# A change to a kernel

A Trainium2 kernel in raw Bass. Each change is traced through the code before it is run; then its result is given, and at the end why.

## The inputs

From the reference program:

~~~python
D_MODEL = 1024
BATCH = 1
SEQ = 512
DEPTH = 2
N_A_LAYERS = DEPTH // 2
N_B_LAYERS = DEPTH - N_A_LAYERS
EXPAND = 2
D_A = EXPAND * D_MODEL
POOL_WINDOWS = (2, 4, 8, 16)
N_POOL_GROUPS = len(POOL_WINDOWS)
POOL_GW = D_A // N_POOL_GROUPS
ATTN_PAIRS = ((128, 1), (512, 4), (2048, 16))
N_GROUPS = len(ATTN_PAIRS)
N_HEADS = 16
HEAD_DIM = D_MODEL // N_HEADS
D_B = N_HEADS * HEAD_DIM
BLK = 128
DN_ALPHA = (2 * DEPTH) ** 0.25
DN_BETA = (8 * DEPTH) ** -0.25
LN_EPS = 1e-5
NEG_INF = -1e30
DEPTH_2 = 1
MIX_W = 1024
CONV_K = 3
CONV_GROUPS = 8
HEAD_DIM_2 = 64
N_KV = 4
HPG = N_HEADS // N_KV
KV_W = N_KV * HEAD_DIM_2
L_CMP = 32
STRIDE_CMP = 16
CMP_HIDDEN = 128
L_SEL = 64
N_SEL_BLOCKS = 16
WINDOW = 512
Q_BLOCK = 16
CHUNK = 128
GM_GROUPS = 8
GM_GW = MIX_W // GM_GROUPS
N_BRANCH = 3
EPS = 1e-6
NEG = -1e30
A_OFF = 0
A_COLS = 4 * MIX_W
B_OFF = A_OFF + A_COLS
B_COLS = 2 * MIX_W + 6 * KV_W + 3 * N_HEADS
C_OFF = B_OFF + B_COLS
C_COLS = 3 * MIX_W
G_OFF = C_OFF + C_COLS
def setup_inputs(seed=0):
    out = dict(first_inputs(seed))
    for name, value in second_inputs(seed + 1).items():
        if name != "x":
            out[name + "_2"] = value
    for name, value in third_inputs(seed + 2).items():
        if name != "x":
            out[name + "_3"] = value
    return out
def setup_inputs(seed=0):
    import zlib
    import numpy as np
    out = dict(_drawn_inputs(seed))
    spreads = {}
    factors = {'norm2_w_3': 3.184}
    for name, (base, spread) in spreads.items():
        noise = np.random.default_rng([zlib.crc32(name.encode()), seed]).standard_normal(out[name].shape)
        drawn = base * np.exp(spread * noise) if base else spread * noise
        out[name] = __import__('jax').numpy.asarray(drawn.astype(out[name].dtype))
    for name, factor in factors.items():
        out[name] = (out[name] * factor).astype(out[name].dtype)
    return out
~~~

## The kernel

This version passes the check below. Parts that the changes do not touch are left out, as marked.

~~~python
import math
import numpy as np
import concourse.bass as bass
from concourse import mybir
from contextlib import ExitStack
F32 = mybir.dt.float32
F32R = mybir.dt.float32r
ACT = mybir.ActivationFunctionType
ALU = mybir.AluOpType
AX = mybir.AxisListType
P = 128
S = 512
D = 1024
KT = D // P
# ... lines 15 to 18 left out
NH, HD, NG = 16, 64, 3
RING = 8
# ... lines 21 to 23 left out
FT = 22
WINDOWS = (2, 4, 8, 16)
# ... lines 26 to 32 stand in the diff
ROWS_TWO = 16
# ... lines 34 to 38 left out
KEPT_FIRST = 20
KEPT_TAIL = 4
# ... lines 41 to 51 left out
    at, out = 0, {}
# ... lines 53 to 95 left out
def build(nc, d, out_t):
# ... lines 97 to 99 left out
    with ctx:
# ... lines 101 to 114 left out
        def sem(name):
            phase_sems.append(nc.alloc_semaphore(name=name))
            return phase_sems[-1]
        def lasting(name):
            return ctx.enter_context(nc.semaphore(name))
        arena = sb("arena", ARENA * S)
# ... lines 121 to 127 left out
        ring = sb("ring", RING * 1024)
# ... lines 129 to 133 left out
        psum = ctx.enter_context(nc.psum_tensor("psum", [P, 8, S], F32))
# ... lines 135 to 150 left out
        w_in = [lasting(f"w_in{s}") for s in range(RING)]
        w_used = lasting("w_used")
# ... lines 153 to 155 left out
        NHI = 3
        HB = 78
        bk_free = [lasting(f"bk_free{b}") for b in range(8)]
        bk_uses = [0] * 8
        split_no, split_tiles = {}, {}
# ... lines 161 to 163 left out
        def bank_take(pe, b):
            if bk_uses[b]:
                pe.wait_ge(bk_free[b], bk_uses[b])
            bk_uses[b] += 1
# ... lines 168 to 189 left out
        def hi_part(t):
            return as_r(HB + 2 * (split_no[t] % NHI), 2)
        def lo_part(t):
            return ring_r[t % RING][:, 0:1024]
# ... lines 194 to 233 left out
        def three(out, w_hi, w_lo, a_hi, a_lo, start, stop):
            nc.tensor.matmul(out, w_hi, a_hi, start=start, stop=False)
            nc.tensor.matmul(out, w_hi, a_lo, start=False, stop=False)
            return nc.tensor.matmul(out, w_lo, a_hi, start=False, stop=stop)
# ... lines 238 to 537 left out
                def high(o):
                    act.wait_ge(p_raw, o + 1)
                    nc.scalar.activation(p_hi[o], pl[:, o], ACT.Copy).then_inc(p_hi_in, 1)
# ... lines 541 to 676 left out
            v_in = sem("v_in")
# ... lines 678 to 962 left out
                def high(p):
                    act.wait_ge(gate_done, p + 1)
                    nc.scalar.activation(o_hi[p], gated[:, p], ACT.Copy).then_inc(o_hi_in, 1)
# ... lines 966 to 1007 left out
        def hybrid_block(block, squared, summed_k, x_in, x_late_in, shifted):
# ... lines 1009 to 1785 left out
            def _(dve):
# ... lines 1787 to 1849 left out
                def low_m(m):
                    dve.wait_ge(mg_hi_in, m + 1)
                    nc.vector.tensor_tensor(mg_lo[m], mg[:, m], mg_hi[m].bitcast(F32),
                                            ALU.subtract).then_inc(mg_lo_in, 1)
# ... lines 1854 to 1879 left out
                def low_ctx(k):
                    dve.wait_ge(c_hi_in, k + 1)
                    nc.vector.tensor_tensor(ctx_lo[k], ctx_h[:, k], ctx_hi[k].bitcast(F32),
                                            ALU.subtract).then_inc(c_lo_in, 1)
# ... lines 1884 to 1911 left out
                def low_n(k):
                    dve.wait_ge(n_hi_in, k + 1)
                    nc.vector.tensor_tensor(n_lo[k], hn[:, k], n_hi[k].bitcast(F32), ALU.subtract).then_inc(n_lo_in, 1)
# ... lines 1915 to 1928 left out
        def recurrent_heads(block, hn, n_lo_in, kept_in):
# ... lines 1930 to 1932 left out
            H0 = T0 + len(mixed)
            END = H0 + 8 * KT
            heads_at.append(H0)
            to_split(T0, H0 - T0)
            n_hi, n_lo = singles(16, KT), singles(24, KT)
# ... lines 1938 to 1940 left out
# ... lines 1941 to 1947 stand in the diff
            sig_b0 = [tiles(t, 1)[:, 0] for t in (44, 48)]
            @block.sync
            def _(sp):
                sp.wait_ge(kept_in, 32 * KEPT)
                load_tiles(sp, T0 + RING, END - T0)
# ... lines 1953 to 1967 left out
            def _(pe):
                def key_turn(hd):
                    pe.wait_ge(ct_dec, hd + 1)
                    bank_take(pe, 6)
                    for t in range(2):
                        for c in range(2):
                            i = 2 * t + c
                            last = nc.tensor.transpose(psum[:, 6, i * P:(i + 1) * P],
                                                       kcd[hd % 2][:, t, c * P:(c + 1) * P], ident)
                    last.then_inc(ct_tr, 1)
                turns_after = {("c", 9): 0, ("c", 11): 1, ("v", 2): 2, ("c", 13): 3, ("v", 3): 4, ("c", 14): 5,
                               ("v", 5): 6, ("v", 6): 7}
                for job in mixed:
                    kind, i = job
                    t = at_x[job]
                    pe.wait_ge(w_split, split_no[t] + 1)
                    if kind == "c":
                        w_hi, w_lo = parts_of(t)
# ... lines 1986 to 1990 left out
                    else:
                        w_hi, w_lo = parts_of(t, S)
# ... lines 1993 to 2009 left out
            def _(act):
# ... lines 2011 to 2029 left out
                def keys(hd):
                    act.wait_ge(ct_tr, hd + 1)
                    nc.scalar.activation(gates_c[hd], psum[:, 6], ACT.Copy).then_inc(bk_free[6], 1)
                    act.drain().then_inc(ct_kt, 1)
# ... lines 2034 to 2047 left out
# ... lines 2048 to 2054 stand in the diff
                    pair = (2 * p, 2 * p + 1)
                    for hd in pair:
                        inputs(hd)
                    if p == 2:
                        keys(2)
                    for hd in pair:
# ... lines 2061 to 2079 left out
                act.drain().then_inc(v_in, 1)
            @block.vector
            def _(dve):
                for b in range(2):
                    nc.vector.memset(run_c[b][:, :, 0:1], 0.0)
                for p in range(KT // 2):
                    pair = (2 * p, 2 * p + 1)
# ... lines 2087 to 2103 left out
            q_s, g_s = tiles(44, 2), tiles(46, 2)
            k_s = [tiles(48 + 2 * t, 2) for t in range(2)]
            lf = tiles(52, 2)
            run = [tiles(54 + t, 1)[:, 0].rearrange("p (c n) -> p c n", n=CH) for t in range(2)]
            keyed = [tiles(56 + t, 1)[:, 0] for t in range(2)]
            qd, kd = tiles(58, 2), tiles(60, 2)
            lev = [tiles(62 + 2 * b, 2) for b in range(3)]
            sc = tiles(68, 2)
            o_r = tiles(70, 1)[:, 0]
# ... lines 2113 to 2119 stand in the diff
            e_end = small[:, 228:236]
# ... lines 2121 to 2123 left out
            q_exp, kd_done, qd_done = sem("gla_q_exp"), sem("gla_kd_done"), sem("gla_qd_done")
# ... lines 2125 to 2131 stand in the diff
            def _(pool):
                pool.wait_ge(sc_done, NS * KT - 1)
            PART = {"f": 0, "b": 1, "q": 2, "g": 3}
            FROM = {"f": 0, "b": 2, "q": 4, "g": 6}
            UPTO = {"f": 2, "b": 4, "q": 6, "g": 8}
            SEEDS = (4, 5, 0, 1, 2, 3, 6, 7)
            score_freed = {}
            def halves(ap, level):
                v = ap.rearrange("p (b h n) -> p b h n", h=2, n=1 << level)
                return v[:, :, 0], v[:, :, 1]
            def chunk(c):
                return slice(c * CH, (c + 1) * CH)
            def outputs(pe, hd):
                pe.wait_ge(spread, hd + 1)
# ... lines 2146 to 2158 left out
            def part_bank(hd, part):
                return 7 if part == "q" and hd else PART[part] % 2
# ... lines 2161 to 2164 left out
            def squares(act, hd):
                act.wait_ge(out_done, hd + 1)
                if hd:
                    act.wait_ge(head_done, hd)
                nc.scalar.activation(o_r, psum[:, 6], ACT.Square).then_inc(sq_done, 1)
# ... lines 2170 to 2173 left out
            def root_exp(act):
                act.drain()
                nc.scalar.activation(o_r, o_r, ACT.Exp, scale=-0.5).then_inc(rt_done, 1)
            def roots(act, hd):
                root_log(act, hd)
                root_exp(act)
            def head_out(dve, hd):
                dve.wait_ge(rt_done, hd + 1)
                dve.wait_ge(gate_in, hd + 1)
                nc.vector.scalar_tensor_tensor(yg[:, hd], psum[:, 6], pcol("gnorm_w"), o_r, ALU.mult,
                                               ALU.mult).then_inc(bk_free[6], 1)
                dve.drain()
# ... lines 2186 to 2220 stand in the diff
                    b = 2 + s % 2
                    pe.wait_ge(lev_done, s + 1)
                    bank_take(pe, b)
# ... lines 2224 to 2234 stand in the diff
                def key_turn(hd, t):
                    if t == 0:
                        pe.wait_ge(kd_done, hd + 1)
                    bank_take(pe, 4 + t)
                    for c in range(3):
                        last = nc.tensor.transpose(psum[:, 4 + t, chunk(c)], kd[:, t, chunk(c + t)], ident)
                    last.then_inc(tr_done, 1)
                def chunk_sums(hd, t):
                    pe.wait_ge(kt_done, 2 * hd + t + 1)
                    bank_take(pe, 4 + t)
                    for c in range(3):
                        last = nc.tensor.matmul(psum[:, 4 + t, chunk(c)], k_t[t][:, chunk(c)],
                                                vx[:, hd, chunk(c + t)], start=True, stop=True)
                    last.then_inc(kv_done, 1)
                def seed_state(n):
                    h, b = SEEDS[n], 6 + n % 2
                    pe.wait_ge(ct_kt, h + 1)
                    bank_take(pe, b)
                    for t in range(2):
                        for c in range(2):
                            last = nc.tensor.matmul(psum[:, b, t * P:(t + 1) * P],
# ... lines 2256 to 2285 stand in the diff
            def _(act):
                def gates(hd, part):
                    t = PART[part]
                    act.wait_ge(w_used, H0 + 8 * hd + UPTO[part])
# ... lines 2290 to 2292 left out
                    nc.scalar.activation(k_s[t][:, hd % 2], psum[:, t], ACT.Sigmoid,
                                         scale=-1.0).then_inc(bk_free[t], 1)
# ... lines 2295 to 2304 left out
                def query(hd):
                    b = part_bank(hd, "q")
                    act.wait_ge(w_used, H0 + 8 * hd + UPTO["q"])
                    nc.scalar.activation(q_s[:, hd % 2], psum[:, b], ACT.Copy).then_inc(bk_free[b], 1)
                    act.drain().then_inc(q_in, 1)
                def gate_silu(hd):
                    act.wait_ge(w_used, H0 + 8 * hd + UPTO["g"])
                    if hd >= 2:
                        act.wait_ge(head_done, hd - 1)
# ... lines 2314 to 2320 stand in the diff
                    if hd:
                        act.wait_ge(tr_done, 2 * hd)
                        act.wait_ge(st_done, 2 * hd)
                    rf = run[0]
                    nc.scalar.activation(kd[:, 1], keyed[1], ACT.Exp)
                    for c in range(4):
                        nc.scalar.activation(kd[:, 0, chunk(c)], keyed[0][:, chunk(c)], ACT.Exp, scale=-1.0,
# ... lines 2328 to 2330 left out
                def query_decays(hd):
# ... lines 2332 to 2335 left out
                    for c in range(4):
                        last = nc.scalar.activation(qd[:, 1, chunk(c)], rb[:, c], ACT.Exp, scale=-1.0,
                                                    bias=total_b[:, c:c + 1])
                    last.then_inc(q_exp, 1)
                def keys(hd, t):
                    act.wait_ge(tr_done, 2 * hd + t + 1)
                    if hd:
                        act.wait_ge(kv_done, 2 * (hd - 1) + t + 1)
# ... lines 2344 to 2351 stand in the diff
                    n = CH // w
                    for r in range(n):
                        at = slice((r ^ 1) * w, ((r ^ 1) + 1) * w)
                        p = slice(r * w, (r + 1) * w)
                        last = nc.scalar.activation(
                            sc[p, hd % 2].rearrange("p (c n) -> p c n", n=CH)[:, :, at],
# ... lines 2358 to 2369 stand in the diff
                    nc.scalar.activation(sig_b0[i], psum[:, 0], ACT.Sigmoid).then_inc(bk_free[0], 1)
                    act.drain().then_inc(b_in, 1)
                def high(k):
                    act.wait_ge(head_done, k + 1)
                    nc.scalar.activation(y_hi[k], yg[:, k], ACT.Copy).then_inc(y_hi_in, 1)
# ... lines 2375 to 2377 left out
                query(0)
# ... lines 2379 to 2428 stand in the diff
            def _(dve):
# ... lines 2430 to 2434 left out
                def clip(hd):
                    dve.wait_ge(front_in, hd + 1)
                    nc.vector.tensor_scalar(lf, lf, 1e-6, 1.0, ALU.max, ALU.min).then_inc(clipped, 1)
                def sums(hd):
# ... lines 2439 to 2450 left out
                    for t, op in ((0, ALU.subtract), (1, ALU.add)):
                        nc.vector.tensor_tensor(keyed[t], run[t].rearrange("p c n -> p (c n)"), keyed[t], op)
                    dve.drain().then_inc(summed, 1)
                def decayed_queries(hd):
                    dve.wait_ge(q_exp, hd + 1)
                    for t in range(2):
# ... lines 2457 to 2468 stand in the diff
                    shape = [P, S // (2 * w), w]
                    ref_f = f[:, :, 0, w - 1:w].to_broadcast(shape)
                    ref_b = b[:, :, 1, 0:1].to_broadcast(shape)
                    nc.vector.tensor_tensor(k_lo, ref_f, f_key, ALU.subtract)
                    nc.vector.tensor_tensor(q_hi, f[:, :, 1], ref_f, ALU.subtract)
# ... lines 2474 to 2503 stand in the diff
                        dve.wait_ge(out_done, hd)
                    for c in range(3):
# ... lines 2506 to 2511 left out
                        last = nc.vector.scalar_tensor_tensor(st[t][:, at], src, end, psum[:, 4 + t, chunk(at)],
# ... lines 2513 to 2515 left out
                        dve.drain()
# ... lines 2517 to 2522 stand in the diff
                seed_out(2)
                diff(0)
                diff(1)
                for n in range(3, KT):
                    seed_out(n)
# ... lines 2528 to 2567 stand in the diff
                           roots, head_out):
# ... lines 2569 to 2571 left out
            n_hi, n_lo = singles(16, KT), singles(24, KT)
# ... lines 2573 to 2596 left out
            B0 = T0 + KEPT_TAIL + len(order)
            O0 = B0 + KT
            U0 = O0 + KT
            D0 = U0 + 2 * FT
            END = D0 + FT
            to_split(T0 + 2 * KEPT_TAIL, END - T0 - 2 * KEPT_TAIL)
            bank, turn = {}, {0: 0, 3: 0}
            for job in order:
# ... lines 2605 to 2607 left out
# ... lines 2608 to 2614 stand in the diff
# ... lines 2615 to 2625 left out
# ... lines 2626 to 2639 stand in the diff
            @block.gpsimd
            def _(pool):
# ... lines 2642 to 2661 left out
                for i in range(KEPT_TAIL, len(order)):
                    halve_tiles(pool, at[order[i]], 1)
                    if i in side_at:
                        m, part = side_at[i]
# ... lines 2666 to 2713 left out
            def _(act):
# ... lines 2715 to 2740 left out
                def products(m):
# ... lines 2742 to 2744 left out
                    for i in range(SIDE):
                        t = TAPS - SIDE + i
                        last = nc.scalar.activation(side_parts[i], upad[m % 3][:, t:t + S], ACT.Copy,
                                                    scale=pcol("cv_w", 8 * t + m))
# ... lines 2749 to 2787 left out
            def _(dve):
# ... lines 2789 to 2854 left out
                def low_c(k):
                    dve.wait_ge(c_hi_in, k + 1)
                    nc.vector.tensor_tensor(c_lo[k], psum[:, (2, 5)[k % 2]], y_hi[k].bitcast(F32),
                                            ALU.subtract).then_inc(c_lo_in, 1)
# ... lines 2859 to 2861 left out
                nc.vector.tensor_tensor(psum[:, 7], psum[:, 7], sq[:, 0], ALU.subtract).then_inc(var_in, 1)
# ... lines 2863 to 2888 left out
            def _(pe):
# ... lines 2890 to 2892 left out
                for m in range(KT):
                    tile_columns(pe, O0 + m, m % 4, m_hi, m_lo, lo_sem=mg_lo_in if m == 0 else None)
# ... lines 2895 to 2901 left out
            def _(dve):
                def low(m):
                    dve.wait_ge(mg_hi_in, m + 1)
                    nc.vector.tensor_tensor(m_lo[m], mg[:, m], m_hi[m].bitcast(F32),
                                            ALU.subtract).then_inc(mg_lo_in, 1)
                for m in range(KT):
                    dve.wait_ge(w_used, B0 + (2 if m < 2 else m + 1))
# ... lines 2909 to 2920 left out
                for m in range(KT):
# ... lines 2922 to 2925 left out
                    dve.wait_ge(w_used, O0 + m + 1)
# ... lines 2927 to 2930 left out
                def low2(k):
                    dve.wait_ge(h_hi_in, k + 1)
                    nc.vector.scalar_tensor_tensor(h_lo[k], h2[:, k], mod[:, 24 + k, 0:1], h_hi[k].bitcast(F32),
                                                   ALU.add, ALU.subtract).then_inc(h_lo_in, 1)
# ... lines 2935 to 2941 left out
# ... lines 2942 to 2960 stand in the diff
                nc.scalar.activation(psum[:, 7], st2[:, 0], ACT.Exp, scale=-0.5).then_inc(root2, 1)
# ... lines 2962 to 2982 left out
            def _(act):
# ... lines 2984 to 2988 left out
                def high(f):
                    act.wait_ge(gt_raw, f + 1)
                    if f == 0:
                        act.wait_ge(w_used, U0)
                    nc.scalar.activation(t_hi[f], gt[:, f], ACT.Copy).then_inc(gt_hi_in, 1)
                for f in range(FT):
                    b = u_bank(f)
                    act.wait_ge(w_used, U0 + (2 if f == 0 else 2 * f + 1))
                    if f >= 3:
                        act.wait_ge(u_used, f - 2)
                    nc.scalar.activation(grid[f % 3][:, 1:GH + 1, 1:GW + 1],
# ... lines 3000 to 3011 stand in the diff
            @block.vector
            def _(dve):
# ... lines 3014 to 3029 left out
                def mul(f):
                    b = v_bank(f)
                    dve.wait_ge(w_used, U0 + 2 * f + 2)
# ... lines 3033 to 3035 left out
                def low(f):
                    dve.wait_ge(gt_hi_in, f + 1)
                    nc.vector.tensor_tensor(t_lo[f], gt[:, f], t_hi[f].bitcast(F32),
                                            ALU.subtract).then_inc(gt_lo_in, 1)
# ... lines 3040 to 3052 left out
            def _(pe):
                for m in range(KT):
                    bank_take(pe, m % 4)
                    for k in range(FT):
# ... lines 3057 to 3060 left out
                        if i % KT == 0:
                            pe.wait_ge(w_split, split_no[t] + 1)
                        w_hi, w_lo = parts_of(t)
# ... lines 3064 to 3073 left out
            def _(dve):
                for m in range(KT):
# ... lines 3076 to 3079 left out
                    dve.wait_ge(w_used, D0 + -(-(m + 1) * FT // KT))
# ... lines 3081 to 3085 left out
                for m in range(5):
                    nc.vector.tensor_tensor(x[:, m], x[:, m], st3[:, 1], ALU.mult)
# ... lines 3088 to 3095 stand in the diff
                    if m >= 3:
                        act.wait_ge(o_added, m - 2)
                    nc.scalar.activation(sq3[:, m % 2] if m else st3[:, 1], x[:, m], ACT.Square).then_inc(o_sq, 1)
                    nc.scalar.activation(x[:, m], x[:, m], ACT.Copy, scale=pcol("final_w", m))
# ... lines 3100 to 3103 left out
                nc.scalar.activation(st3[:, 1], st3[:, 0], ACT.Exp, scale=-0.5).then_inc(o_root, 1)
# ... lines 3105 to 3150 left out
def host(inp):
    a = {k: np.asarray(v) for k, v in inp.items()}
    pair = np.stack([blocks(a["w_in_a"][0][:, :2048]), blocks(a["w_in_a"][0][:, 2048:])], axis=1)
# ... lines 3154 to 3163 left out
        at = P * pr
# ... lines 3165 to 3213 left out
    for name, key in (("g_pre", "g_pre_2"), ("g_post", "g_post_2"),
                      ("b_ada", "b_ada_2"), ("conv_w", "conv_w_2"), ("conv_b", "conv_b_2")):
        par[name] = cols(a[key])
    w = a["w_in_3"][0]
    part = [w[:, i * D:(i + 1) * D] for i in range(9)]
# ... lines 3219 to 3228 left out
    for name, key in (("b_mod", "b_mod_3"), ("norm1_w", "norm1_w_3"), ("gnorm_w", "hg_gnorm_w_3"),
                      ("cv_w", "cv_dw_w_3"), ("cv_b", "cv_dw_b_3"), ("cv_ln_w", "cv_ln_w_3"),
                      ("cv_ln_b", "cv_ln_b_3"), ("norm2_w", "norm2_w_3"), ("ffn_w", "ffn_dw_w_3"),
                      ("ffn_b", "ffn_dw_b_3"), ("final_w", "final_norm_w_3")):
# ... lines 3233 to 3237 left out
def tables():
# ... lines 3239 to 3261 left out
    d = t - 16 * np.arange(N_CMP)[None, None, :] - 31
# ... lines 3263 to 3275 stand in the diff
def kernel(**inputs):
# ... lines 3277 to 3289 left out
~~~

## The check

Each version is built for the chip and then run in the instruction-level simulator with its race detector on. The run must end, and the outputs must be finite and agree with the reference within bounds. A version can fail by a data race, a semaphore race, a deadlock, NaN or inf, wrong values, a read of memory that it has not written, or a refusal by the build. The simulator fills memory that was never written with NaN and refuses most reads of bytes that still belong to an earlier tile.

## Change 1, to the kernel above

~~~diff
--- before.py
+++ after.py
@@ -26,7 +26,6 @@
 MASKED = 1e33
 CTX = 256
 CH = 128
-LEVELS = 7
 EARLY = 6
 EARLY_G1 = 4
 ROW_SLOTS = 7
@@ -1941,7 +1940,9 @@
             seed = [tiles(40 + 2 * t, 2).rearrange("p a (h n) -> p (a h) n", n=P) for t in range(2)]
             yg = tiles(32, KT)
             ones = arena[:, 77 * S + 256:77 * S + 512]
-            NS = 8
+            NS = 6
+            SUB = 8
+            SMALL = 2.0 ** -26
             v_in, mask_in = sem("gla_v_in"), sem("gla_mask_in")
             b_in, y_hi_in = sem("t_b_in"), sem("t_y_hi")
             y_hi = singles(8, KT)
@@ -2048,7 +2049,7 @@
                 act.wait_ge(kept_in, 32 * KEPT)
                 for r in range(4):
                     strip = slice(32 * r, 32 * r + 32)
-                    act.dma_start(arena[strip, 74 * S:74 * S + 192].rearrange("p (l n) -> p l n", n=32),
+                    act.dma_start(arena[strip, 74 * S:74 * S + 160].rearrange("p (l n) -> p l n", n=32),
                                   d["gla_mask"].rearrange("p (l n) -> p l n", n=P)[strip, :, strip]).then_inc(mask_in, 16)
                 gate_out_c(3)
                 for p in range(KT // 2):
@@ -2113,7 +2114,8 @@
             k_t = [arena[:, 71 * S + t * 384:71 * S + (t + 1) * 384] for t in range(2)]
             st = [arena[:, 71 * S + 768 + t * 384:71 * S + 768 + (t + 1) * 384].rearrange("p (c n) -> p c n", n=P)
                   for t in range(2)]
-            mask = arena[:, 74 * S:74 * S + 192].rearrange("p (l n) -> p l n", n=32)
+            mask = arena[:, 74 * S:74 * S + 160].rearrange("p (l n) -> p l n", n=32)
+            back_diag = arena[:, 75 * S:75 * S + 128].rearrange("p (c n) -> p c n", n=32)
             near = arena[:, 74 * S + 192:74 * S + 448].rearrange("p (b c n) -> p b c n", b=2, n=32)
             ones_h = ones[:, 0:P]
             total_b = small[:, 224:228]
@@ -2125,7 +2127,7 @@
             tr_done, kt_done, kv_done, st_done = sem("gla_tr_done"), sem("gla_kt_done"), sem("gla_kv_done"), sem("gla_st_done")
             diff_done, exp_done, lev_done, sc_done = (sem("gla_diff_done"), sem("gla_exp_done"), sem("gla_lev_done"),
                                                       sem("gla_sc_done"))
-            spread = sem("gla_spread")
+            spread, diag_in = sem("gla_spread"), sem("gla_diag_in")
             out_done, sq_done, var_done, rt_done = sem("gla_out_done"), sem("gla_sq_done"), sem("gla_var_done"), sem("gla_rt_done")
             head_done = sem("gla_head_done")
             @block.gpsimd
@@ -2186,35 +2188,33 @@
                 nc.vector.tensor_tensor(yg[:, hd], yg[:, hd], g_s[:, hd % 2], ALU.mult).then_inc(head_done, 1)
             @block.tensor
             def _(pe):
-                def project_half(hd, part, half):
-                    t = H0 + 8 * hd + FROM[part]
-                    n_t = UPTO[part] - FROM[part]
-                    b = part_bank(hd, part)
-                    if half == 0:
-                        for u in range(t, t + n_t):
-                            pe.wait_ge(w_in[u % RING], 16 * (u // RING + 1))
-                        bank_take(pe, b)
-                    for k in range(4 * half, 4 * half + 4):
-                        w_hi, w_lo = (lo_part(u).rearrange("p (b m) -> p b m", m=P) for u in (t, t + 1))
-                        last = three(psum[:, b], w_hi[:, k], w_lo[:, k], n_hi[k], n_lo[k], k == 0, k == KT - 1)
-                    if half:
-                        last.then_inc(w_used, n_t)
-                def tail_half(i, half):
-                    t, b = END + 2 * i, (0, 1, 0, 0)[i]
-                    if half == 0:
+                def project(hd, g):
+                    part, k = "fbqg"[g // KT], g % KT
+                    t, b = H0 + 8 * hd + FROM[part], part_bank(hd, part)
+                    if k == 0:
                         for u in (t, t + 1):
                             pe.wait_ge(w_in[u % RING], 16 * (u // RING + 1))
                         bank_take(pe, b)
                     w_hi, w_lo = (lo_part(u).rearrange("p (b m) -> p b m", m=P) for u in (t, t + 1))
-                    for k in range(4 * half, 4 * half + 4):
-                        last = three(psum[:, b], w_hi[:, k], w_lo[:, k], n_hi[k], n_lo[k], k == 0, k == KT - 1)
-                    if half:
+                    last = three(psum[:, b], w_hi[:, k], w_lo[:, k], n_hi[k], n_lo[k], k == 0, k == KT - 1)
+                    if k == KT - 1:
+                        last.then_inc(w_used, 2)
+                def project_tail(g):
+                    i, k = g // KT, g % KT
+                    t, b = END + 2 * i, (0, 1, 0, 0)[i]
+                    if k == 0:
+                        for u in (t, t + 1):
+                            pe.wait_ge(w_in[u % RING], 16 * (u // RING + 1))
+                        bank_take(pe, b)
+                    w_hi, w_lo = (lo_part(u).rearrange("p (b m) -> p b m", m=P) for u in (t, t + 1))
+                    last = three(psum[:, b], w_hi[:, k], w_lo[:, k], n_hi[k], n_lo[k], k == 0, k == KT - 1)
+                    if k == KT - 1:
                         last.then_inc(w_used, 2)
                 def level_strip(i, r):
                     key = slice(32 * r, 32 * r + 32)
-                    if i < 5 or i == NS - 1:
+                    if i < 4:
                         return key, key
-                    w = 1 << i
+                    w = 1 << (i + 1)
                     at = (r * 32 // w ^ 1) * w
                     return key, slice(at, at + w)
                 def scores(s):
@@ -2224,11 +2224,10 @@
                     score_freed[s] = bk_uses[b]
                     hd, i = divmod(s, NS)
                     for c in range(4):
-                        rhs = q_s[:, hd % 2, chunk(c)] if i == NS - 1 else lev[(s + 1) % 3][:, 1, chunk(c)]
+                        rhs = lev[(s + 1) % 3][:, 1, chunk(c)]
                         for r in range(4):
                             key, query = level_strip(i, r)
-                            near_i = i < 5 or i == NS - 1
-                            to = psum[key, b, 32 * c:32 * c + 32] if near_i else psum[key, b, chunk(c)][:, query]
+                            to = psum[key, b, 32 * c:32 * c + 32] if i < 4 else psum[key, b, chunk(c)][:, query]
                             last = nc.tensor.matmul(to, lev[(s + 1) % 3][:, 0, chunk(c)][:, key], rhs[:, query],
                                                     start=True, stop=True)
                     last.then_inc(sc_done, 1)
@@ -2256,30 +2255,34 @@
                                                     gates_c[h][:, (2 * t + c) * P:(2 * t + c + 1) * P],
                                                     vc[:, h, c * P:(c + 1) * P], start=(c == 0), stop=(c == 1))
                     last.then_inc(ct_kv, 1)
-                for i, part in enumerate("fbqg"):
-                    for half in range(2):
-                        project_half(0, part, half)
-                        if i == 0 and half == 1:
-                            pe.wait_ge(v_in, 1)
-                        if i:
-                            seed_state(2 * i + half - 2)
+                for h in range(KT):
+                    for g in range(4 * h, 4 * h + 4):
+                        project(0, g)
+                    if h == 1:
+                        pe.wait_ge(v_in, 1)
+                    if h >= 2:
+                        seed_state(h - 2)
                 seed_state(KT - 2)
                 seed_state(KT - 1)
                 stay_busy(pe, 0, 2)
                 pe.wait_ge(seeds, 1)
                 for hd in range(KT):
+                    upto = (0, 6, 11, 16, 21, 27, 32) if hd + 1 < KT else (0, 6, 11, 16, 20, 24, 32)
                     for i in range(NS):
                         scores(NS * hd + i)
-                        if hd and i == (5 if hd + 1 < KT else 2):
+                        if hd and i == (4 if hd + 1 < KT else 2):
                             mean_square(pe, hd - 1)
-                        if i in (4, 5):
-                            key_turn(hd, i - 4)
-                        if i in (6, 7):
-                            chunk_sums(hd, i - 6)
-                        if hd + 1 < KT:
-                            project_half(hd + 1, "fbqg"[i // 2], i % 2)
-                        else:
-                            tail_half(i // 2, i % 2)
+                        if i == 3:
+                            key_turn(hd, 0)
+                            key_turn(hd, 1)
+                        if i == 5:
+                            chunk_sums(hd, 0)
+                            chunk_sums(hd, 1)
+                        for g in range(upto[i], upto[i + 1]):
+                            if hd + 1 < KT:
+                                project(hd + 1, g)
+                            else:
+                                project_tail(g)
                         if i == 0 and hd:
                             outputs(pe, hd - 1)
             @block.scalar
@@ -2314,7 +2317,7 @@
                     nc.scalar.activation(g_s[:, hd % 2], psum[:, 1], ACT.Silu).then_inc(bk_free[1], 1)
                     act.drain().then_inc(gate_in, 1)
                 def level_exp(s):
-                    act.wait_ge(diff_done, s - s // NS + 1)
+                    act.wait_ge(diff_done, s + 1)
                     nc.scalar.activation(lev[(s + 1) % 3], lev[(s + 1) % 3], ACT.Exp).then_inc(exp_done, 1)
                 def key_decays(hd):
                     act.wait_ge(summed, hd + 1)
@@ -2344,8 +2347,8 @@
                     nc.scalar.activation(k_t[t], psum[:, 4 + t, 0:384], ACT.Copy).then_inc(bk_free[4 + t], 1)
                     act.drain().then_inc(kt_done, 1)
                 def copy_far(s):
-                    hd, level = divmod(s, NS)
-                    w, b = 1 << level, 2 + s % 2
+                    hd, i = divmod(s, NS)
+                    w, b = 1 << (i + 1), 2 + s % 2
                     act.wait_ge(sc_done, s + 1)
                     if hd >= 2:
                         act.wait_ge(out_done, hd - 1)
@@ -2358,12 +2361,12 @@
                             psum[p, b].rearrange("p (c n) -> p c n", n=CH)[:, :, at], ACT.Copy)
                     last.then_inc(bk_free[b], 1)
                 def spread_near(hd):
-                    act.wait_ge(bk_free[3], score_freed[NS * hd + NS - 1])
+                    act.wait_ge(bk_free[3], score_freed[NS * hd + 3])
                     for r in range(4):
                         strip = slice(32 * r, 32 * r + 32)
                         last = nc.scalar.activation(
                             sc[strip, hd % 2].rearrange("p (c n) -> p c n", n=CH)[:, :, strip],
-                            near[strip, hd % 2], ACT.Copy)
+                            near[strip, hd % 2], ACT.Copy, scale=1.0 / SMALL)
                     last.then_inc(spread, 1)
                 def tail_sigmoid(i):
                     act.wait_ge(w_used, END + 4 * i + 2)
@@ -2379,50 +2382,53 @@
                 level_exp(0)
                 level_exp(1)
                 for hd in range(KT):
+                    more = hd + 1 < KT
                     for i in range(NS):
                         s = NS * hd + i
-                        if i in (6, 7):
-                            copy_far(s - 1)
-                        if i == 0 and hd:
-                            spread_near(hd - 1)
-                        if i == 7 and hd + 1 == KT:
-                            spread_near(hd)
-                        if i == 6:
-                            keys(hd, 1)
-                        if i == 6 and hd + 1 < KT:
-                            query(hd + 1)
-                        if i + 2 < NS - 1:
+                        if i == 0:
+                            if hd:
+                                copy_far(s - 1)
+                                spread_near(hd - 1)
                             level_exp(s + 2)
-                        elif i + 2 >= NS and hd + 1 < KT:
+                            gate_silu(hd)
+                            if hd:
+                                squares(act, hd - 1)
+                        elif i == 1:
                             level_exp(s + 2)
-                        if i == 0:
-                            gate_silu(hd)
-                        if i == 0 and hd:
-                            squares(act, hd - 1)
-                        if i == 1:
                             key_decays(hd)
-                        if i == 2:
+                        elif i == 2:
+                            level_exp(s + 2)
                             query_decays(hd)
-                        if i == 6 and hd and hd + 1 < KT:
-                            root_exp(act)
-                        if i == 3 and hd + 1 == KT:
-                            roots(act, hd - 1)
-                        if i == 5:
-                            keys(hd, 0)
-                        if hd + 1 < KT:
-                            if i == 4:
+                            if not more:
+                                tail_sigmoid(0)
+                        elif i == 3:
+                            level_exp(s + 2)
+                            if more:
                                 gates(hd + 1, "f")
                                 gates(hd + 1, "b")
-                            if i == 5:
+                            else:
+                                roots(act, hd - 1)
+                        elif i == 4:
+                            keys(hd, 0)
+                            keys(hd, 1)
+                            if more:
                                 logs(hd + 1)
                                 if hd:
                                     root_log(act, hd - 1)
-                        elif i in (2, 5):
-                            tail_sigmoid(i // 3)
-                        elif i == 4:
-                            high(0)
-                            high(1)
-                        elif i == 7:
+                            else:
+                                high(0)
+                                high(1)
+                            copy_far(s)
+                        elif more:
+                            query(hd + 1)
+                            level_exp(s + 1)
+                            if hd:
+                                root_exp(act)
+                            level_exp(s + 2)
+                        else:
+                            tail_sigmoid(1)
+                            copy_far(s)
+                            spread_near(hd)
                             for k in range(2, KT - 1):
                                 high(k)
             @block.vector
@@ -2457,12 +2463,24 @@
                         last = nc.vector.tensor_tensor(qd[:, t], qd[:, t], q_s[:, hd % 2], ALU.mult)
                     last.then_inc(qd_done, 1)
                 def diff(s):
-                    hd, level = divmod(s, NS)
-                    w = 1 << level
-                    k_lo, k_hi = halves(lev[(s + 1) % 3][:, 0], level)
-                    q_lo, q_hi = halves(lev[(s + 1) % 3][:, 1], level)
+                    hd, i = divmod(s, NS)
+                    keys_, queries = lev[(s + 1) % 3][:, 0], lev[(s + 1) % 3][:, 1]
                     if s >= 3:
                         dve.wait_ge(sc_done, s - 2)
+                    if i < 2:
+                        keys_, queries, key = (v.rearrange("p (b n) -> p b n", n=SUB)
+                                               for v in (keys_, queries, keyed[i]))
+                        r = run[i].rearrange("p c (b n) -> p (c b) n", n=SUB)
+                        at = SUB // 2 - 1 + i
+                        ref = r[:, :, at:at + 1].to_broadcast([P, S // SUB, SUB])
+                        nc.vector.tensor_tensor(keys_, key if i else ref, ref if i else key, ALU.subtract)
+                        nc.vector.tensor_tensor(queries, ref if i else r, r if i else ref,
+                                                ALU.subtract).then_inc(diff_done, 1)
+                        return
+                    level = i + 1
+                    w = 1 << level
+                    k_lo, k_hi = halves(keys_, level)
+                    q_lo, q_hi = halves(queries, level)
                     f, b = (r.rearrange("p c (b h n) -> p (c b) h n", h=2, n=w) for r in run)
                     f_key = halves(keyed[0], level)[0]
                     b_key = halves(keyed[1], level)[1]
@@ -2474,30 +2492,35 @@
                     nc.vector.tensor_tensor(q_lo, ref_b, b[:, :, 0], ALU.subtract)
                     nc.vector.tensor_tensor(k_hi, b_key, ref_b, ALU.subtract).then_inc(diff_done, 1)
                 def fill(s):
-                    hd, level = divmod(s, NS)
-                    if level == 0:
+                    hd, i = divmod(s, NS)
+                    if i == 0:
                         dve.wait_ge(q_in, hd + 1)
-                    dve.wait_ge(exp_done, s - s // NS + 1)
-                    nc.vector.tensor_tensor(lev[(s + 1) % 3][:, 1], lev[(s + 1) % 3][:, 1], q_s[:, hd % 2],
-                                            ALU.mult).then_inc(lev_done, 1)
-                def diagonal(s):
-                    hd = s // NS
-                    dve.wait_ge(sc_done, s - 2)
-                    nc.vector.tensor_tensor(lev[(s + 1) % 3][:, 0], k_s[0][:, hd % 2], k_s[1][:, hd % 2],
-                                            ALU.add).then_inc(lev_done, 1)
+                    dve.wait_ge(exp_done, s + 1)
+                    nc.vector.scalar_tensor_tensor(lev[(s + 1) % 3][:, 1], lev[(s + 1) % 3][:, 1],
+                                                   SMALL if i < 4 else 1.0, q_s[:, hd % 2], ALU.mult,
+                                                   ALU.mult).then_inc(lev_done, 1)
                 def pick(s):
                     hd, i = divmod(s, NS)
                     b = 2 + s % 2
                     dve.wait_ge(sc_done, s + 1)
-                    if i:
-                        prior = s - 1 if i < NS - 1 else s - 3
-                        dve.wait_ge(bk_free[2 + prior % 2], score_freed[prior])
+                    if i == 2:
+                        dve.wait_ge(diag_in, hd + 1)
+                    elif i:
+                        dve.wait_ge(bk_free[2 + (s - 1) % 2], score_freed[s - 1])
                     elif hd >= 2:
                         dve.wait_ge(spread, hd - 1)
-                    nc.vector.copy_predicated(
-                        near[:, hd % 2],
-                        mask[:, min(i, 5)].unsqueeze(1).to_broadcast([P, 4, 32]).bitcast(mybir.dt.int32),
-                        psum[:, b, 0:P].rearrange("p (c n) -> p c n", n=32)).then_inc(bk_free[b], 1)
+                    def take(to, m):
+                        return nc.vector.copy_predicated(
+                            to, mask[:, m].unsqueeze(1).to_broadcast([P, 4, 32]).bitcast(mybir.dt.int32),
+                            psum[:, b, 0:P].rearrange("p (c n) -> p c n", n=32))
+                    last = take(near[:, hd % 2], i)
+                    if i == 1:
+                        last = take(back_diag, 4)
+                    last.then_inc(bk_free[b], 1)
+                    if i == 1:
+                        dve.drain()
+                        nc.vector.tensor_tensor(near[:, hd % 2], near[:, hd % 2], back_diag,
+                                                ALU.add).then_inc(diag_in, 1)
                 def states(hd, t):
                     dve.wait_ge(kv_done, 2 * hd + t + 1)
                     if hd:
@@ -2517,6 +2540,7 @@
                     dve.sem_inc(st_done, 1)
                 seed_out(0)
                 nc.vector.memset(run[1][:, :, 0:1], 0.0)
+                nc.vector.memset(back_diag, 0.0)
                 seed_out(1)
                 clip(0)
                 sums(0)
@@ -2528,40 +2552,39 @@
                 dve.drain().then_inc(seeds, 1)
                 dve.wait_ge(mask_in, 64)
                 for hd in range(KT):
+                    more = hd + 1 < KT
                     for i in range(NS):
                         s = NS * hd + i
                         if 1 <= i <= 4 or s == 0:
                             fill(s)
-                        if i == NS - 3:
+                        if i == 0:
+                            if hd:
+                                states(hd - 1, 1)
+                            diff(s + 2)
+                        elif i < 4:
+                            pick(s - 1)
+                            diff(s + 2)
+                            if i == 3:
+                                decayed_queries(hd)
+                        elif i == 4:
+                            if more:
+                                clip(hd + 1)
+                            pick(s - 1)
                             fill(s + 1)
-                        if i == 0 and hd:
-                            states(hd - 1, 1)
-                        if i == 5 and hd + 1 < KT:
-                            clip(hd + 1)
-                        if 1 <= i <= 5:
-                            pick(s - 1)
-                        if i == NS - 3:
-                            diagonal(s + 2)
-                        if i + 2 < NS - 1:
-                            diff(s + 2)
-                        elif i + 2 >= NS and hd + 1 < KT:
-                            diff(s + 2)
-                        if i == 7:
-                            if hd + 1 < KT:
+                            if more:
+                                sums(hd + 1)
+                                diff(s + 2)
+                            else:
+                                head_out(dve, hd - 1)
+                        else:
+                            if more:
+                                diff(s + 2)
                                 fill(s + 1)
-                            pick(s)
-                        if i == 4:
-                            fill(s + 1)
-                            decayed_queries(hd)
-                        if hd and i == (7 if hd + 1 < KT else 4):
-                            head_out(dve, hd - 1)
-                        if i == 7:
                             states(hd, 0)
-                            if hd == KT - 1:
+                            if not more:
                                 states(hd, 1)
-                        if hd + 1 < KT:
-                            if i == 5:
-                                sums(hd + 1)
+                            elif hd:
+                                head_out(dve, hd - 1)
             w_at[0] = END
             return head_done, out_done, b_in, y_hi_in, sig_b0, outputs, mean_square, squares, roots, head_out
         def recurrent_tail(block, mod, a2, head_done, out_done, b_in, y_hi_in, sig_b0, outputs, mean_square, squares,
@@ -2608,7 +2631,6 @@
                 bank[job] = (1, 0, 2)[turn[0] % 3] if first == 0 else 3 + turn[3] % 2
                 turn[first] += 1
             acc_banks = (5, 7)
-            A_HI = ()
             y_lo_in = sem("t_y_lo")
             g_in, c_in = sem("t_g_in"), sem("t_c_in")
             glu_done, hg_done, conv_done = sem("t_glu_done"), sem("t_hg_done"), sem("t_conv_done")
@@ -2626,14 +2648,6 @@
             o_done, o_sq, o_sum, o_root = sem("t_o_done"), sem("t_o_sq"), sem("t_o_sum"), sem("t_o_root")
             o_scaled, o_ready, o_ready2, stored = (sem("t_o_scaled"), sem("t_o_ready"), sem("t_o_ready2"),
                                                    sem("t_stored"))
-            def high_of(act, t):
-                if t in A_HI:
-                    i = split_no[t]
-                    act.wait_ge(w_in[t % RING], 16 * (t // RING + 1))
-                    act.wait_ge(w_used, split_tiles[i - NHI] + 1)
-                    nc.scalar.activation(hi_part(t), ring[:, t % RING * 1024:(t % RING + 1) * 1024],
-                                         ACT.Copy)
-                    act.drain().then_inc(w_hi_in, 1)
             @block.sync
             def _(sp):
                 load_tiles(sp, T0 + RING, END - T0 - RING)
@@ -2942,19 +2956,15 @@
                 low2(KT - 1)
             @block.scalar
             def _(act):
-                for t in range(B0 - 2 + NHI, B0 + NHI):
-                    high_of(act, t)
                 for m in range(KT):
                     act.wait_ge(mg_raw, m + 1)
                     nc.scalar.activation(m_hi[m], mg[:, m], ACT.Copy).then_inc(mg_hi_in, 1)
-                    high_of(act, B0 + m + NHI)
                 nc.scalar.preload_act_table_set(LN_EXP)
                 for m in range(KT):
                     act.wait_ge(x_done, m + 1)
                     if m >= 3:
                         act.wait_ge(sq_added, m - 2)
                     nc.scalar.activation(sq2[:, m % 2] if m else st2[:, 1], x[:, m], ACT.Square).then_inc(sq_done, 1)
-                    high_of(act, O0 + m + NHI)
                 act.wait_ge(sum_done, 1)
                 nc.scalar.activation(st2[:, 0], psum[:, 7], ACT.Ln, bias=ccol("eps"))
                 act.drain()
@@ -3000,12 +3010,10 @@
                                          psum[:, b].rearrange("p (r c) -> p r c", c=GW),
                                          ACT.Copy).then_inc(bk_free[b], 1)
                     act.drain().then_inc(u_in, 1)
-                    high_of(act, U0 + 2 * f + NHI)
                     if f >= 1:
                         gelu(f - 1)
                     if f >= 2:
                         high(f - 2)
-                    high_of(act, U0 + 2 * f + 1 + NHI)
                 gelu(FT - 1)
                 high(FT - 2)
                 high(FT - 1)
@@ -3088,8 +3096,6 @@
                     dve.drain().then_inc(o_ready, 1)
             @block.scalar
             def _(act):
-                for m in range(FT):
-                    high_of(act, D0 + m)
                 nc.scalar.preload_act_table_set(LN_EXP)
                 for m in range(KT):
                     act.wait_ge(o_done, m + 1)
@@ -3263,13 +3269,10 @@
     cmp_dist = np.where(d >= 0, d, MASKED).reshape(P, -1)
     out = {"con": con, "dist0": dist0, "dist12": dist12, "rel": rel, "cmp_dist": cmp_dist}
     s, t = p[:, None], p[None, :]
-    masks = []
-    for level in range(LEVELS):
-        pair = (s >> (level + 1)) == (t >> (level + 1))
-        lower_s = ((s >> level) & 1) == 0
-        lower_t = ((t >> level) & 1) == 0
-        if level < 5:
-            masks.append(pair & (lower_s != lower_t))
+    near = (s >> 3) == (t >> 3)
+    masks = [near & (s <= t), near & (s > t)]
+    for level in (3, 4):
+        masks.append(((s >> (level + 1)) == (t >> (level + 1))) & ((s >> level) != (t >> level)))
     masks.append(s == t)
     out["gla_mask"] = np.concatenate(masks, axis=1)
     return {n: np.ascontiguousarray(v, dtype=np.float32) for n, v in out.items()}
~~~

### Trace

1. Hunks in order.
 - `LEVELS` goes; `NS` 8 to 6; `SUB = 8`, `SMALL = 2^-26`.
 - Mask DMA and view shrink from 192 to 160 columns at arena 74*S. New `back_diag` at 75*S..75*S+128, new semaphore `diag_in`.
 - PE: `project`/`project_tail` work by k step; `level_strip` uses `i < 4` and `w = 1 << (i + 1)`; the diagonal score is gone; key turns and chunk sums are paired at i = 3 and i = 5.
 - ACT: `level_exp` waits `s + 1`; `copy_far`, `spread_near` (scale 2^26) and the head schedule are renumbered.
 - DVE: `diff`, `fill`, `pick` and the schedule change; `diagonal` goes; `back_diag` gets a memset.
 - `A_HI`/`high_of` go; the host masks become five.

2. Is the arithmetic the same sum? Old levels 0, 1, 2 plus the diagonal cover an 8x8 block. New i=0 forms `ref - key` and `r - ref` on run[0], the signs of old `k_lo`/`q_hi`; i=1 forms `key - ref` and `ref - r` on run[1], the signs of `k_hi`/`q_lo`. Refs sit at index 3 and 4, as `w - 1` and the first of the upper half did. Scores lie [key, query]; the masks take s <= t forward and s > t backward. The diagonal gets the forward key from i=0, and the backward key through `take(back_diag, 4)` and the add, matching the old `k_s[0] + k_s[1]`. Masks 2 and 3 are levels 3 and 4, and i=2,3 give level i+1. i=4,5 give w = 32 and 64. The sum agrees.

3. Does an exponent overflow? `clip` holds the gate at 1e-6, so one step is at most 13.8. A key sits up to 4 steps on the growing side: e^55. A query sits up to 3: e^41. The unmasked product e^96 would exceed fp32, but `fill` multiplies the query by 2^-26 (e^-18), giving about e^78; with 128 channels and a modest q, about e^85, below e^88.7. Smallest useful factors, e^-55 * e^-18, stay normal. `scale=1.0 / SMALL` undoes it exactly for the near part, and i=4,5 use 1.0. Closed.

4. Counts on the lev ring. DVE emits diff 0, 1, then 6hd+2..5 at i=0..3, 6hd+6 at i=4, 6hd+7 at i=5. ACT emits `level_exp` 0, 1, then s+2 at i=0..3, and s+1, s+2 at i=5: the same sequence. Fill: 0, then 1..4, 5 at i=4, 6 at i=5. Each stage is one per s, so the waits `diff_done s+1`, `exp_done s+1`, `lev_done s+1` hold. Reuse of slot (s+1)%3 waits `sc_done, s - 2`, which means scores s-3 finished. In the last head diff ends at 47, exp at 47, fill at 47. `sc_done` totals 48, and Pool waits for 47.

5. Score banks 2 and 3. NS is even, so i=0,2,4 use bank 2 and i=1,3,5 bank 3. Each use is freed once: picks 0..3 on DVE, `copy_far` 4 and 5 on ACT. Pick 1 reads the bank twice and increments on the second. `spread_near` waits on `score_freed[NS * hd + 3]`, a bank 3 use. PE is traced first, so the dictionary is filled.

6. Does PE see `copy_far(5)` before `outputs`? Bank 3's free is waited only by scores(6hd+7), after `outputs` at i=0. But `outputs` waits `spread`, incremented by the later activation of `spread_near` on the same ACT queue, which the Trainium skill calls strict FIFO, with updates fired on completion. Sound, and the last head already had that form.

7. near/back_diag ordering. Pick 1 waits for pick 0 through `bk_free[2]`; it copies to both, then `dve.drain()`, then adds. Pick 2 waits `diag_in, hd + 1`; pick 3 waits for pick 2. The next head's write of `back_diag` follows the earlier `diag_in` wait. The memset is followed by `dve.drain().then_inc(seeds, 1)` before the first pick. near[hd%2] is reused only after `spread, hd - 1`.

8. Does the add read unwritten bytes? At hd=0 and 1 it reads all 32 columns of near, while only the 8x8 diagonal blocks are written; masks 2 and 3 come later. No printed line initialises near. The arena is one tensor shared by all phases, so column 74*S+192 probably holds earlier finite data, and those elements get +0 and are then overwritten. Lines showing an earlier writer are left out. This remains a risk, without effect on values. Likewise whether 75*S is idle is unseen; every printed range avoids it (st ends at 74*S, near at 74*S+448, ones begins at 77*S+256).

9. Deadlock, middle head. PE i=0: scores(6hd) needs the fill from the previous i=5 and `copy_far(4)`; project f takes bank 0, whose previous f product gates freed at the previous i=3 (other uses of the bank are unseen). i=1: b takes bank 1 after `gate_silu(hd)` at ACT i=0, which needs g finished at PE's previous i=5. i=3: key turns need `kd_done` (ACT i=1) and banks 4, 5 from `states`, issued at DVE's previous i=5 and at i=0. q takes 7 at i=3 and ends at g=23 in i=4, before ACT `query` at i=5. g takes bank 1 at i=4 after gates b at ACT i=3. ACT i=4 `logs` needs clip, on DVE i=4 right after `fill(s)`; `root_log` needs `mean_square` at PE i=4. DVE i=5: `states(hd, 0)` needs chunk sums at PE i=5, which need `keys` at ACT i=4; `head_out` needs `root_exp` at ACT i=5. No cycle in the printed lines.

10. Last head. Tail 0 ends at g=7 in i=1, tail 1 takes bank 1 at g=8 in i=1, tail 2 bank 0 at i=3, ending g=23 in i=4; tail 3 takes bank 0 at i=5 after `tail_sigmoid(1)`, whose END+6 is reached at i=4. `mean_square` runs at i=2 with its bank unseen. Bank 1 would now be held by tail 1. Bank 7 would already have blocked the old middle heads, since q held it from i=4 to ACT i=6, but in the last head no q takes it. Bank 0 fits: `tail_sigmoid(0)` frees it at ACT i=2 and `roots` at i=3 before tail 2. No printed line proves a conflict.

11. WAR of q_s: `query(hd+1)` reuses the slot of head hd-1. Fills of hd-1 precede scores that ACT waited on; `decayed_queries(hd-1)` precedes `outputs`, seen by `squares` through `out_done`. Closed. The early `sums(hd+1)` at i=4 follows diff 5 on the same queue; its waits on ACT readers are left out, though ACT's decays are at i=1,2 and its logs at i=4 come later on that queue.

12. Operands: broadcasts [P,64,1] to [P,64,8] match the 3-D views; five masks of 32 columns make 160; the immediate scalar form is used elsewhere. `A_HI = ()` made `high_of` a no-op, so its removal loses no wait.

13. Nothing printed fails with certainty. The riskiest new access is the full-width add on near at head 0; the values are repaired by pick 2, which waits `diag_in`, and pick 3, which waits for pick 2. The unseen bank of `mean_square` and the use of 75*S come next. The forecast is that it passes.

Verdict before the run: it passes the check (chance of passing: 73 in 100).

### Result

The version passed the check. It also gave the right result on a Trainium2 chip.

## Why change 1 passed

A near version produced NaN or inf:

~~~text
NonfiniteError: psum has 1 nonfinite elements, 0.006103515625%
~~~

From that version to this one:

~~~diff
--- before.py
+++ after.py
@@ -1943,4 +1943,5 @@
             NS = 6
             SUB = 8
+            SMALL = 2.0 ** -26
             v_in, mask_in = sem("gla_v_in"), sem("gla_mask_in")
             b_in, y_hi_in = sem("t_b_in"), sem("t_y_hi")
@@ -2366,5 +2367,5 @@
                         last = nc.scalar.activation(
                             sc[strip, hd % 2].rearrange("p (c n) -> p c n", n=CH)[:, :, strip],
-                            near[strip, hd % 2], ACT.Copy)
+                            near[strip, hd % 2], ACT.Copy, scale=1.0 / SMALL)
                     last.then_inc(spread, 1)
                 def tail_sigmoid(i):
@@ -2496,6 +2497,7 @@
                         dve.wait_ge(q_in, hd + 1)
                     dve.wait_ge(exp_done, s + 1)
-                    nc.vector.tensor_tensor(lev[(s + 1) % 3][:, 1], lev[(s + 1) % 3][:, 1], q_s[:, hd % 2],
-                                            ALU.mult).then_inc(lev_done, 1)
+                    nc.vector.scalar_tensor_tensor(lev[(s + 1) % 3][:, 1], lev[(s + 1) % 3][:, 1],
+                                                   SMALL if i < 4 else 1.0, q_s[:, hd % 2], ALU.mult,
+                                                   ALU.mult).then_inc(lev_done, 1)
                 def pick(s):
                     hd, i = divmod(s, NS)
~~~

The easiest place to break is the range of the 8-wide sub-block. At i=0 the reference sits at index 3 of 8. A key at index 7 therefore grows by 4 steps and a query at index 0 by 3, and each step is at most 13.8 because `clip` holds the gate at 1e-6. These pairs are masked out, but the matmul still computes them: 7 × 13.8 gives about e^96.7, above fp32's e^88.7. At i=1 the reference sits at index 4, with the same 4 and 3 on the other side.

`SMALL if i < 4 else 1.0` multiplies the query by 2^-26, about e^-18. The worst term falls to about e^78.7, or about e^83.5 summed over 128 channels, which leaves room for q. `scale=1.0 / SMALL` removes the power of two exactly from the picked scores.

The near version differs only in these lines and stopped with `psum has 1 nonfinite elements`. Its percentage is 1 in 16384. The message names no instruction; a score matmul at i=0 or i=1 is the likely writer. A mask applied after the matmul does not stop such an overflow from landing in PSUM. The range rule comes from the code, and the message confirms it.

The trace in hindsight. The forecast was right. Step 3 decided it: it named the e^96 product, which arises in pairs that the mask discards only after the matmul, and the 2^-26 that closes it, and the near version's message bears this out. Recounted: 4 plus 3 steps, 2^-26 as e^-18, 48 scores, 160 mask columns, and the `upto` splits.

Step 3's "modest q" was an assumption; the run settles it for these inputs. Step 8 (unwritten `near`, use of 75*S) and step 10 (the unseen bank of `mean_square`) rested on left-out lines, as did part of step 11 (the waits inside `sums`). The pass settles that none of them fails the check, and the right result on the chip agrees.

To carry over. When a change widens a block whose scores are a product of two exponentials about one reference, bound the product for the pairs that the mask discards as well, since the matmul computes them before the mask applies.
